# A change to a kernel

A Trainium2 kernel in raw Bass. Each change is traced through the code before it is run; then its result is given, and at the end why.

## The inputs

From the reference program:

~~~python
D_MODEL = 1024
BATCH = 1
SEQ = 256
DEPTH = 2
N_MIXERS = 4
EPS = 1e-6
MACARON_W = 0.5
D_FF = 2816
ROPE_BASE = 10000.0
REL_BUCKETS = 32
REL_MAX_DIST = 128
MLA_HEADS = 16
MLA_Q_RANK = 384
MLA_KV_RANK = 256
MLA_NOPE = 64
MLA_ROPE = 32
MLA_V = 64
MLA_Q_BLOCK = 128
RWKV_HEAD = 64
RWKV_HEADS = D_MODEL // RWKV_HEAD
RWKV_DECAY_LORA = 64
RWKV_A_LORA = 64
RWKV_GATE_LORA = 160
RWKV_GN_EPS = 64e-5
MOBA_HEADS = 16
MOBA_HEAD_DIM = D_MODEL // MOBA_HEADS
MOBA_BLOCK = 256
MOBA_TOPK = 3
MOBA_Q_CHUNK = 32
RET_HEADS = 4
RET_DK = D_MODEL // RET_HEADS
RET_DV = 2 * D_MODEL // RET_HEADS
RET_CHUNK = 128
RET_GN_EPS = 1e-5
DEPTH_2 = 1
CTX_LEN = 256
GRID_W = 64
MIX_WIDTH = D_MODEL
HY_WIDTH = MIX_WIDTH // 2
HG_WIDTH = MIX_WIDTH - HY_WIDTH
HG_HEADS = 4
HG_HEAD_DIM = HG_WIDTH // HG_HEADS
HY_ORDER = 2
HY_SHORT = 3
HY_BANDS = 16
HY_POS_DIM = 2 * HY_BANDS + 1
HY_FILTER_HIDDEN = 64
HY_DECAY_TARGET = 1e-2
HY_FAST_DECAY = 0.3
HY_SLOW_DECAY = 1.5
HY_WINDOW_SHIFT = 0.05
def setup_inputs(seed=0):
    out = dict(first_inputs(seed))
    for name, value in second_inputs(seed + 1).items():
        if name != "x":
            out[name + "_2"] = value
    return out
def setup_inputs(seed=0):
    import zlib
    import numpy as np
    out = dict(_drawn_inputs(seed))
    spreads = {}
    factors = {'mla_q_norm': 4.717,
     'rwkv_wd1': 4.492,
     'rwkv_wd2': 4.583,
     'rwkv_a0': 3.289,
     'rwkv_gn_b': 6.034,
     'ctx_2': 8.0,
     'c_ctx_2': 8.0,
     'norm1_g_2': 2.968,
     'hy_conv_b_2': 6.742,
     'hy_pos_b1_2': 3.593,
     'hy_freq1_2': 8.0,
     'hy_freq2_2': 8.0,
     'hy_norm_g_2': 4.83,
     'hg_lb_2': 6.098,
     'hg_norm_g_2': 6.924,
     'norm2_g_2': 5.123}
    for name, (base, spread) in spreads.items():
        noise = np.random.default_rng([zlib.crc32(name.encode()), seed]).standard_normal(out[name].shape)
        drawn = base * np.exp(spread * noise) if base else spread * noise
        out[name] = jnp.asarray(drawn.astype(out[name].dtype))
    for name, factor in factors.items():
        out[name] = (out[name] * factor).astype(out[name].dtype)
    return out
~~~

## The kernel

This version passes the check below. Parts that the changes do not touch are left out, as marked.

~~~python
from contextlib import ExitStack
import numpy as np
import concourse.bass as bass
from concourse import mybir
P = 128
D = 1024
KT = D // P
T = 256
TT = T // P
FF = 2816
FG = 256
NG = FF // FG
# ... lines 13 to 19 stand in the diff
NOPE, ROPE = 64, 32
QK = NOPE + ROPE
HD = 64
# ... lines 23 to 27 left out
GRID = 64
NE = 16
CAP = 2 * T // NE
EFF = 2048
# ... lines 32 to 38 stand in the diff
F32 = mybir.dt.float32
BF16 = mybir.dt.bfloat16
# ... lines 41 to 44 left out
def layout(sizes):
    at, out = 0, {}
# ... lines 47 to 58 left out
CON, NCON = layout([
# ... lines 60 to 66 left out
def shape_constants():
    con = np.zeros((P, NCON), np.float32)
# ... lines 69 to 81 left out
    for lev in range(NLEV):
# ... lines 83 to 122 left out
    first, last = np.log(1e-2) / 1.5, np.log(1e-2) / 0.3
# ... lines 124 to 214 left out
def build(nc, a, out):
    with ExitStack() as ctx:
# ... lines 217 to 219 left out
        def sem(name):
            if name not in sems:
                sems[name] = ctx.enter_context(nc.semaphore(name))
            return sems[name]
        ring = sb("ring", NRING * SLOT)
        xT = sb("xT", KT * T)
        hT_sq = sb("hT_sq", 2 * KT * T)
        hT, sq = hT_sq[:, 0:KT * T], hT_sq[:, KT * T:]
        vec = sb("vec", NVEC)
        con = sb("con", NCON)
# ... lines 230 to 232 left out
        coef = sb("coef", 64)
        rstd = sb("rstd", T)
        sil = sb("sil", 2 * T)
        hid = sb("hid", 2 * T)
        small = sb("small", 256)
        zeros = sb("zeros", 512, BF16)
        ARENA = 32368
# ... lines 240 to 244 left out
        ps = ctx.enter_context(nc.psum_tensor("ps", [P, 8, 512], F32))
        def v(name, i=0, n=1):
            o, _ = VEC[name]
            return vec[:, o + i:o + i + n]
# ... lines 249 to 251 left out
        def ar(off, n):
            assert off + n <= ARENA, (off, n)
            return arena[:, off:off + n]
        def tiles(ap, b=T):
            return ap.rearrange("p (a b) -> p a b", b=b)
        x3, h3, sq3 = (tiles(t[:, :]) for t in (xT, hT, sq))
# ... lines 258 to 260 left out
        ident, ones, blk = k("ident"), k("ones"), k("blk")
        def slot(seq):
            s = seq % NRING
            return ring[:, s * SLOT:(s + 1) * SLOT]
        def ada_slot(j):
            return tiles(ar(ADA0 + j * SLOT, SLOT), D)
        def acc(m):
            return ps[:, 2 + m // 2, (m % 2) * T:(m % 2 + 1) * T]
# ... lines 269 to 275 stand in the diff
            return ap.unsqueeze(1).to_broadcast([ap.shape[0], n, ap.shape[1]])
        m_c = tiles(ar(0, 6 * T))
        m_q = tiles(ar(1536, HEADS * T))
        m_k = tiles(ar(5632, HEADS * T))
        m_v = tiles(ar(9728, TT * D), D)
# ... lines 281 to 296 left out
        c_ab, c_ak, c_rb, c_rk, c_vs, c_bt, c_kt, c_y, c_t, c_tt = (
# ... lines 298 to 342 left out
        mix3 = h3
        y_c = tiles(ar(B1 + 8192, 3072))
        y_t = ar(B1 + 11264, 3072).rearrange("p (t c) -> p t c", t=TT)
        y_cc = tiles(ar(B1 + 4096, 1024), HYW)
# ... lines 347 to 379 stand in the diff
        block = ctx.enter_context(nc.Block())
        def slot_done(seq):
            if seq < 3:
                return "mla_in", 6
            if seq < 6:
# ... lines 385 to 406 left out
        def _(sp):
# ... lines 408 to 411 left out
            def tables():
                sp.dma_start(con[:, head:], a["con"][:, head:]).then_inc(sem("tables_landed"), 16)
                sp.dma_start(c_rows[:, D:], a["c_rows"][:, D:]).then_inc(sem("tables_landed"), 16)
            def ada_round(r, wait):
                for j in range(NADA):
                    if wait:
                        sp.wait_ge(sem("ada_used"), 4 * r - 3 + j)
                    sp.dma_start(ada_slot(j).rearrange("p a b -> p (a b)"), a["ada"][4 * r + j, :, :]) \
                        .then_inc(sem(f"ada_landed{j}"), 16)
            def ffn_group(t):
                sp.wait_ge(sem("gate_used"), t + 1)
                sp.dma_start(gate_w[:, :], a["ffn_gate"][t, :, :]).then_inc(sem("gate_landed"), 16)
                sp.wait_ge(sem("gate_up_ready"), 2 * t + 1)
                sp.dma_start(up_w[:, :], a["ffn_up"][t, :, :]).then_inc(sem("up_landed"), 16)
                sp.wait_ge(sem("down_used"), t + 1)
                sp.dma_start(down_w[:, :], a["ffn_down"][t, :, :]).then_inc(sem("down_landed"), 16)
# ... lines 428 to 432 left out
            def load(seq):
                if seq >= NRING:
# ... lines 435 to 442 stand in the diff
                if r == 0:
                    start()
            ffn(0)
            tables()
            for seq in range(SEQ_MLA, SEQ_RWKV):
# ... lines 448 to 452 left out
            sp.wait_ge(sem("rwkv_y"), KT)
            ffn(3, 0, 2)
            sp.wait_ge(sem("x_ready"), 5 * KT)
            for dst, name in ((big, "big"), (f_win, "win"), (f_pos, "pos_w"), (f_bias.rearrange("p a b -> p (a b)"), "hy_bias")):
                sp.dma_start(dst, a[name]).then_inc(sem("filter_landed"), 16)
            ffn(3, 2)
            for seq in range(SEQ_B2, SEQ_B2 + NRING):
# ... lines 460 to 490 stand in the diff
            def landed(seq):
                pe.wait_ge(sem(f"ring_landed{seq % NRING}"), 16 * (seq // NRING + 1))
            def norm(i):
                for kt in range(KT):
                    pe.wait_ge(sem("squares"), 4 * i + kt // 2 + 1)
                    last = mm(norm_sums(i), ones, sq3[:, kt, :], start=kt == 0, stop=kt == KT - 1)
                last.then_inc(sem("norm_sum"), 1)
            def h_part(i, kt):
                pe.wait_ge(sem("h_ready"), KT * (i - 1) + kt + 1)
            def open_banks(b0, signals=()):
                for b in range(4):
                    mm_ = mm(ps[:, b0 + b, :], zeros[:, 0:P], zeros[:, :], start=True, stop=False, skip_group_check=True)
                    if b < len(signals):
                        mm_.then_inc(sem(signals[b]), 1)
# ... lines 505 to 511 left out
                            pe.wait_ge(sem("gate_landed"), 16 * t + 16)
# ... lines 513 to 520 left out
                            pe.wait_ge(sem("up_landed"), 16 * t + 16)
# ... lines 522 to 545 left out
            def k_outer(out_of, seq0, rhs3, done, kts=range(KT), ready=None):
                for kt in kts:
# ... lines 548 to 551 left out
                    for m in range(KT):
                        last = mm(out_of(m), slot(seq0 + kt // 2)[:, (kt % 2) * D + m * P:(kt % 2) * D + (m + 1) * P],
                                  rhs3[:, kt, :], start=(kt == 0 and m % 2 == 0), stop=kt == KT - 1,
                                  skip_group_check=True)
# ... lines 556 to 559 left out
            def mla():
# ... lines 561 to 652 left out
                k_outer(acc, 8, m_o, "proj_slot")
            def heads(bank, lhs, rhs, start=True, stop=True):
                for kt in range(KT):
                    for r in (slice(0, 64), slice(64, 128)):
# ... lines 657 to 670 stand in the diff
                for n, (buf, o) in enumerate(((r_g, 0), (r_b, 64))):
                    pe.wait_ge(sem("rwkv_mix"), n + 1)
# ... lines 673 to 718 left out
                for p, (name, left, right) in enumerate(c_first):
                    for c in range(NCH):
# ... lines 721 to 729 left out
                        heads((4 * p + c) % 8, left[:, :, cut], k("i64") if right is None else right[:, :, cut]) \
                            .then_inc(sem("rw_first"), 1)
                for lev in range(1, 6):
                    n = 4 * (lev - 1)
                    for c in range(NCH):
# ... lines 735 to 748 stand in the diff
                    if c < NCH:
                        o = 2 + c % 2
                        heads(0, c_ak[c], c_vs[c], stop=c == 0)
# ... lines 752 to 763 left out
                        heads(1, c_tt[c], c_y[c]).then_inc(sem("rw_u"), 1)
                        pe.wait_ge(sem("rw_u_s"), c + 1)
                        if c < NCH - 1:
                            heads(4, c_bt[c], c_t[c], start=False).then_inc(sem("rw_ds"), 1)
                        heads(o, c_rb[c], c_t[c], start=False).then_inc(sem("rw_o"), 1)
# ... lines 769 to 802 left out
                    pe.wait_ge(sem("x_ready"), 6 * KT)
# ... lines 804 to 840 left out
            def hgrn():
                pe.wait_ge(sem("hg_gates"), 1)
                pe.wait_ge(sem("b2_evac"), len(B2_UNITS))
                pe.wait_ge(sem("hy_mixed"), 4)
# ... lines 845 to 882 left out
                for h in range(HGH):
                    o, e0 = half(2, h), slice(h * P, (h + 1) * P)
# ... lines 885 to 892 left out
                last.then_inc(sem("hg_out"), 1)
# ... lines 894 to 896 left out
                last.then_inc(sem("hg_out"), 1)
# ... lines 898 to 927 left out
            def hyena_back():
                pe.wait_ge(sem("hy_normed"), 1)
                for m in range(4):
                    for tt in range(TT):
                        last = tr(ps[:, 2 + m, tt * P:(tt + 1) * P], y_m[:, tt, m * P:(m + 1) * P], ident)
                    last.then_inc(sem("hy_back"), 1)
# ... lines 934 to 1011 stand in the diff
                                last = mm(ps[q:q + 32, 3, :], e_hT[:, i, 32 * n:32 * n + 32],
# ... lines 1013 to 1030 stand in the diff
            norm(0)
            ffn(0, 1)
            norm(1)
            mla()
            norm(2)
# ... lines 1036 to 1048 left out
            hgrn()
            b2_out()
# ... lines 1051 to 1062 stand in the diff
            def copy(dst, src):
                return f(dst, src, ACT.Copy)
# ... lines 1065 to 1067 left out
            def root(buf):
                n_root[0] += 1
                act.wait_ge(sem("root_in"), n_root[0])
                f(buf, buf, ACT.Sqrt).then_inc(sem("root_out"), 1)
            n_shift = [0]
            def norm(i, ready, src=x3, dst=h3, shift=None):
                if i >= 1:
                    act.wait_ge(sem("norm_sum"), i)
                for b in range(4):
                    if ready is not None:
                        act.wait_ge(sem("x_ready"), KT * (ready - 1) + 2 * b + 2)
                    f(sq3[:, 2 * b:2 * b + 2, :], src[:, 2 * b:2 * b + 2, :], ACT.Square).then_inc(sem("squares"), 1)
                root(rstd[:, :])
                if shift is not None:
                    for m in range(KT):
                        act.wait_ge(sem("h_scaled"), KT * n_shift[0] + m + 1)
                        f(dst[:, m, :], dst[:, m, :], ACT.Identity, bias=shift[:, m:m + 1]).then_inc(sem("h_ready"), 1)
                    n_shift[0] += 1
            def modulated(i, ready, layer, s):
                at = 72 * layer + 24 * s
# ... lines 1088 to 1095 left out
            def mla():
# ... lines 1097 to 1112 left out
                def exponentials(b):
# ... lines 1114 to 1117 left out
                    for hh in range(4):
                        f(m_p0[b % 2][:, hh, :], ps[:, s, hh * P:(hh + 1) * P], ACT.Exp, bias=st[:, 8 + hh:9 + hh],
                          scale=QK ** -0.5, accum_out=st[:, 16 + hh:17 + hh]).then_inc(sem("mla_exp"), 1)
                        f(m_p1[b % 2][:, hh, :], half(s + 1, hh), ACT.Exp, bias=st[:, 12 + hh:13 + hh],
                          scale=QK ** -0.5, accum_out=st[:, 20 + hh:21 + hh]).then_inc(sem("mla_exp"), 1)
# ... lines 1123 to 1134 left out
            def heads(bank):
                return tiles(ps[:, bank, :], HD)
# ... lines 1137 to 1178 left out
                    act.wait_ge(sem("rw_Y"), n + 1)
# ... lines 1180 to 1226 left out
            def hgrn():
# ... lines 1228 to 1235 left out
                act.wait_ge(sem("hg_out"), 1)
                copy(g_F[:, 0], two(ps[:, 2:4, :])).then_inc(sem("hg_os"), 1)
                act.wait_ge(sem("hg_os"), 1)
                f(sq3[:, 0:4, :], g_F[:, 0], ACT.Square).then_inc(sem("hg_os"), 1)
                root(g_F[:, 1])
            def hyena_step(u):
# ... lines 1242 to 1246 left out
                elif u == HY_TURN:
                    for i in range(6):
                        act.wait_ge(sem("hy_turned"), i + 1)
                        copy(y_t[:, i // 3, (i % 3) * HYW:(i % 3 + 1) * HYW], ps[:, 2 + i, :]).then_inc(sem("hy_rows"), 1)
# ... lines 1251 to 1256 left out
            def hyena_back():
                for m in range(4):
                    act.wait_ge(sem("hy_back"), m + 1)
# ... lines 1260 to 1292 stand in the diff
            modulated(0, None, 0, 0)
            ffn(0)
            modulated(1, 1, 0, 1)
            act.wait_ge(sem("tables_landed"), 32)
            f(c_rows[:, D:], c_rows[:, D:], ACT.Silu).then_inc(sem("c_ready"), 1)
# ... lines 1298 to 1310 left out
            norm(6, 6)
            norm(7, 7, shift=mods[:, 144:152])
            b2_in()
            hyena_back()
            hgrn()
# ... lines 1316 to 1324 stand in the diff
            pool.wait_ge(sem("h_ready"), 5 * KT)
            for c in range(NCH):
                for buf in (c_t[c], c_tt[c]):
                    nc.gpsimd.tensor_copy(buf, bcm(k("i64"), KT)).then_inc(sem("rw_ident"), 1)
        @block.vector
        def _(dve):
            n_order = [0]
            def done(ins):
                n_order[0] += 1
                ins.then_inc(sem("dve_order"), 1)
                dve.wait_ge(sem("dve_order"), n_order[0])
            tt_, ts, stt, cp = (nc.vector.tensor_tensor, nc.vector.tensor_scalar, nc.vector.scalar_tensor_tensor,
# ... lines 1337 to 1348 left out
            def norm(i, src, dst, scale, name="h_scaled"):
                dve.wait_ge(sem("norm_sum"), i + 1)
                inverse_root(ts(rstd[:, :], norm_sums(i), 1.0 / D, EPS, ALU.mult, ALU.add), rstd[:, :])
                for m in range(KT):
                    stt(out=dst[:, m, :], in0=src[:, m, :], scalar=scale[:, m:m + 1], in1=rstd[:, :], op0=ALU.mult, op1=ALU.mult) \
                        .then_inc(sem(name), 1)
            def scale_of(at, g, src=mods, to=0):
                done(stt(out=coef[:, to:to + 8], in0=src[:, at:at + 8], scalar=1.0, in1=g, op0=ALU.add, op1=ALU.mult))
            def gate_of(at, factor):
                done(ts(coef[:, 8:16], mods[:, at:at + 8], factor, None, ALU.mult))
            n_residual = [0]
            def residual(src=None, end=None):
                for m in range(KT):
                    if end and m in (0, 2, 4):
                        dve.wait_ge(sem("out_part"), 3 * n_residual[0] + m // 2 + 1)
                    elif end and m == 6:
                        dve.wait_ge(sem(end[0]), end[1])
                    stt(out=x3[:, m, :], in0=acc(m) if src is None else src(m), scalar=coef[:, 8 + m:9 + m],
                        in1=x3[:, m, :], op0=ALU.mult, op1=ALU.add).then_inc(sem("x_ready"), 1)
                n_residual[0] += 1
# ... lines 1369 to 1474 left out
            def heads(bank):
                return tiles(ps[:, bank, :], HD)
            def rwkv():
                dve.wait_ge(sem("h_ready"), 5 * KT)
# ... lines 1479 to 1550 left out
                        dve.wait_ge(sem("rw_Z"), 4 * (lev - 1) + c + 1)
# ... lines 1552 to 1577 left out
                before = n_order[0]
# ... lines 1579 to 1581 left out
                            op1=ALU.add).then_inc(sem("dve_order"), 1)
                    if m > 0:
                        dve.wait_ge(sem("dve_order"), before + m)
# ... lines 1585 to 1700 left out
                dve.wait_ge(sem("hg_out"), 2)
# ... lines 1702 to 1704 left out
                tt_(mix3[:, 4:8, :], o, g_g, ALU.mult).then_inc(sem("hg_mixed"), 1)
            def hyena():
                rows = T // GRID
# ... lines 1708 to 1731 left out
                        last = tt_((y_m if o else y_z)[:, tt, :], ps[:, 6 + tt, :], y_t[:, tt, HYW * (o + 1):HYW * (o + 2)], ALU.mult)
                    last.then_inc(sem("hy_z"), 1)
# ... lines 1734 to 1748 stand in the diff
                done(red(e_st[:, 2:4], e_aff, AXX, ALU.add))
# ... lines 1750 to 1808 stand in the diff
                at = site(layer, s)
                scale_of(at + 8, v("norm_g", 8 * (3 * layer + s), 8))
                norm(i, x3, h3, coef[:, 0:8])
# ... lines 1812 to 1854 left out
            scale_of(8, v("norm1_g", 0, 8), src=cmods, to=16)
            norm(8, ctx3, hc3, coef[:, 16:24])
            hyena()
            hgrn()
            gate_of(144 + 16, 1.0)
# ... lines 1860 to 1871 stand in the diff
    import concourse.bacc as bacc
# ... lines 1873 to 1883 left out
~~~

## The check

Each version is built for the chip and then run in the instruction-level simulator with its race detector on. The run must end, and the outputs must be finite and agree with the reference within bounds. A version can fail by a data race, a semaphore race, a deadlock, NaN or inf, wrong values, a read of memory that it has not written, or a refusal by the build. The simulator fills memory that was never written with NaN and refuses most reads of bytes that still belong to an earlier tile.

## Change 1, to the kernel above

~~~diff
--- before.py
+++ after.py
@@ -13,7 +13,6 @@
 NFFN = 4
 SLOT = 2048
 NRING = 4
-E_RING = 6
 NADA = 4
 EPS = 1e-6
 HEADS = 16
@@ -32,7 +31,7 @@
 SEQ_MLA = 0
 SEQ_RWKV = 12
 SEQ_B2 = 32
-SEQ_MOE = 52
+SEQ_END = 52
 PER_EXPERT = 12
 ADA_FIRST = 2
 N_MODS = 72 + 72 + 48
@@ -269,7 +268,7 @@
         def half(bank, m):
             return ps[:, bank + m // 2, (m % 2) * T:(m % 2 + 1) * T]
         def norm_sums(i):
-            return ps[:, 0 if i == 10 else 7, 0:T]
+            return ps[:, 7, 0:T]
         def bc(ap, n):
             return ap.unsqueeze(2).to_broadcast([ap.shape[0], ap.shape[1], n])
         def bcm(ap, n):
@@ -347,33 +346,36 @@
         y_ss = tiles(ar(B1 + 5120, 1024), HYW)
         y_z = y_m = tiles(ar(B1 + 16384, 1024), HYW)
         HY_CONV, HY_TURN, HY_FORWARD, HY_INVERSE, HY_NORM = 6, 10, (11, 14), (13, 16), 17
-        e_h = tiles(ar(0, TT * D), D)
-        e_aff = ar(2048, TT * NE).rearrange("p (t e) -> p t e", t=TT)
-        e_rank = ar(2080, TT * NE).rearrange("p (t e) -> p t e", t=TT)
-        e_tie = ar(2112, TT * NE).rearrange("p (t e) -> p t e", t=TT)
-        e_row = ar(2144, T)
-        e_st = ar(2400, 16)
-        e_cmp = tiles(ar(8432, 8 * T))
-        e_early = tiles(ar(2672, TT * T))
-        e_sel = ar(3184, TT * NE * CAP).rearrange("p (t e c) -> p t e c", t=TT, c=CAP)
-        e_rep = ar(4208, P)
-        e_diag = tiles(ar(4336, TT * NE * P), P)
-        e_back = tiles(ar(8432, NE * T))
-        e_x = tiles(ar(12528, KT * NE * CAP), NE * CAP)
-        e_four = [ar(off, TT * NE // 2 * P).rearrange("p (t e r c) -> p t e r c", t=TT, e=NE // 2, c=CAP) for off in (10480, 0)]
-        e_xe = tiles(ar(16624, KT * CAP), CAP)
-        e_s = ar(20976, 512)
-        e_h2 = ar(21488, 512)
-        e_hT = tiles(ar(22000, 512), P)
-        e_y = ar(22512, 512)
-        e_bk = ar(23024, T)
-        E_FIRST, E_SECOND = 4, 10
+        e_sel = ar(8192, TT * NE * CAP).rearrange("p (t e c) -> p t e c", t=TT, c=CAP)
+        e_aff = ar(9216, TT * NE).rearrange("p (t e) -> p t e", t=TT)
+        e_rank = ar(9248, TT * NE).rearrange("p (t e) -> p t e", t=TT)
+        e_tie = ar(9280, TT * NE).rearrange("p (t e) -> p t e", t=TT)
+        e_row = ar(9312, T)
+        e_st = ar(9568, 16)
+        e_early = tiles(ar(9600, TT * T))
+        e_cmp = tiles(ar(10112, 8 * T))
+        e_s = ar(10112, 512)
+        e_h2 = ar(10624, 512)
+        e_hT = tiles(ar(11136, 512), P)
+        e_y = ar(11648, 512)
+        e_xe = tiles(ar(12160, KT * CAP), CAP)
+        e_bk = ar(12416, T)
+        e_wide = ar(12672, TT * P).rearrange("p (t r c) -> p t r c", t=TT, c=CAP)
+        e_pick = tiles(ar(12928, TT * CAP), CAP)
+        e_h = tiles(ar(17152, TT * D), D)
+        e_gate = ar(31488, 512)
         o_row = e_h
-        def first_tokens(kt):
-            return ps[:, kt // 4, (kt % 4) * E_FIRST * CAP:(kt % 4 + 1) * E_FIRST * CAP]
-        def e_slot(j):
-            return (ring[:, 0:2 * SLOT], ring[:, 2 * SLOT:], ar(16880, 2 * SLOT), ar(ARENA - 4 * SLOT, 2 * SLOT),
-                    ar(ARENA - 2 * SLOT, 2 * SLOT), hT_sq[:, :])[j % E_RING]
+        e_slots = [ar(n, 2 * SLOT) for n in (0, 2 * SLOT, 13056, 19200, 19200 + 2 * SLOT, 19200 + 4 * SLOT)] \
+            + [ring[:, 0:2 * SLOT], ring[:, 2 * SLOT:], hT_sq[:, :]]
+        E_RING = len(e_slots)
+        E_LANDED = [(f"ada_landed{j}", 16 * (N_MODS // 8)) for j in range(NADA)] \
+            + [(f"ring_landed{j}", 4 * SEQ_END) for j in range(NRING)] + [("early_landed", 16)]
+        def spread_room(e):
+            return half(4, e) if e < 8 else half(2, e - 8) if e < 12 else half(4, e - 12)
+        def rows(tt):
+            return ps[:, 4 + 2 * tt:6 + 2 * tt, :]
+        def picked_room(e):
+            return ps[:, 1 if e == 0 else 2, 0:KT * CAP], ps[:, 1 if e == 0 else 2, T:2 * T]
         CTX_AT = 4
         FILTER_AT, FILTER_STEPS = 3, 7
         assert FILTER_AT + FILTER_STEPS == NG - 1
@@ -435,8 +437,10 @@
                     name, n = slot_done(seq - NRING)
                     sp.wait_ge(sem(name), n)
                 sp.dma_start(slot(seq), a["ring_w"][seq, :, :]).then_inc(sem(f"ring_landed{seq % NRING}"), 16)
-            def expert_load(e, j):
-                sp.dma_start(e_slot(j), a["experts"][PER_EXPERT * e + j, :, :]).then_inc(sem(f"pair_landed{j % E_RING}"), 16)
+            def expert_load(n):
+                if n >= E_RING:
+                    sp.wait_ge(sem("moe_slot"), n - E_RING + 1)
+                sp.dma_start(e_slots[n % E_RING], a["experts"][n, :, :]).then_inc(sem(E_LANDED[n % E_RING][0]), 16)
             sp.dma_start(c_rows[:, 0:D], a["c_rows"][:, 0:D]).then_inc(sem("c_landed"), 16)
             for r in range(ADA_FIRST):
                 ada_round(r, r > 0)
@@ -460,31 +464,25 @@
                 load(seq)
             sp.wait_ge(sem("filter_done"), 2)
             sp.dma_start(ctx3.rearrange("p a b -> p (a b)"), a["ctxT"]).then_inc(sem("ctx_landed"), 16)
-            for seq in range(SEQ_B2 + NRING, SEQ_MOE):
+            for seq in range(SEQ_B2 + NRING, SEQ_END):
                 load(seq)
-            sp.wait_ge(sem("hg_mixed"), 1)
-            for j in range(2, E_RING - 1):
-                expert_load(0, j)
-            for j in range(2):
-                sp.wait_ge(sem("proj_slot"), 8 + 2 * j + 2)
-                expert_load(0, j)
-            sp.wait_ge(sem("x_ready"), 8 * KT)
+            sp.wait_ge(sem("hy_mixed"), 4)
             sp.dma_start(e_early.rearrange("p a b -> p (a b)"), a["earlier"]).then_inc(sem("early_landed"), 16)
-            sp.wait_ge(sem("e_turned"), 2)
-            expert_load(0, E_RING - 1)
-            with sp.Fori(0, NE - 1) as e:
-                for j in range(E_RING, PER_EXPERT):
-                    sp.wait_ge(sem("moe_slot"), PER_EXPERT * e + (j - E_RING + 1))
-                    expert_load(e, j)
-                for j in range(E_RING):
-                    sp.wait_ge(sem("moe_slot"), PER_EXPERT * e + (PER_EXPERT - E_RING + j + 1))
-                    expert_load(e + 1, j)
-            for j in range(E_RING, PER_EXPERT):
-                sp.wait_ge(sem("moe_slot"), PER_EXPERT * (NE - 1) + j - E_RING + 1)
-                expert_load(NE - 1, j)
-            sp.wait_ge(sem("row_ready"), 1)
-            sp.dma_start(out.rearrange("(t p) n -> p t n", p=P), o_row).then_inc(sem("out_stored"), 16)
-            sp.wait_ge(sem("out_stored"), 16)
+            for n in range(2):
+                expert_load(n)
+            sp.wait_ge(sem("hg_out"), 1)
+            for n in range(2, 6):
+                expert_load(n)
+            for n in range(6, 8):
+                sp.wait_ge(sem("proj_slot"), 8 + 2 * (n - 6) + 2)
+                expert_load(n)
+            sp.wait_ge(sem("e_turned"), 3)
+            for n in range(8, PER_EXPERT * NE):
+                expert_load(n)
+            for tt in range(TT):
+                sp.wait_ge(sem("row_ready"), tt + 1)
+                sp.dma_start(out[tt * P:(tt + 1) * P, :], o_row[:, tt, :]).then_inc(sem("out_stored"), 16)
+            sp.wait_ge(sem("out_stored"), 16 * TT)
         @block.tensor
         def _(pe):
             mm, tr = nc.tensor.matmul, nc.tensor.transpose
@@ -657,14 +655,6 @@
                         last = mm(ps[r, bank, kt * HD:(kt + 1) * HD], lhs[r, kt, :], rhs[r, :] if len(rhs.shape) == 2 else rhs[r, kt, :],
                                   start=start and (stop or kt == 0), stop=stop, skip_group_check=True)
                 return last
-            def blocks(bank, lhs, rhs, to=None):
-                for kt in range(KT):
-                    for q in range(4) if to is None else (0, 2):
-                        r, i, j, o = (q, q % 2, q % 2, q) if to is None else (q, 1, 0, q + 1) if to == "below" else (q + 1, 0, 1, q)
-                        r, o = slice(32 * r, 32 * r + 32), slice(32 * o, 32 * o + 32)
-                        last = mm(ps[o, bank, kt * HD + 32 * j:kt * HD + 32 * j + 32], lhs[r, kt, 32 * i:32 * i + 32],
-                                  rhs[r, kt, 32 * j:32 * j + 32], start=True, stop=True, skip_group_check=True)
-                return last
             def rwkv():
                 pe.wait_ge(sem("rwkv_mix"), 1)
                 landed(12)
@@ -735,14 +725,14 @@
                         pe.wait_ge(sem("rw_T"), n + c + 1)
                         if lev == 1:
                             pe.wait_ge(sem("rw_first_a"), 9 + c)
-                        blocks(c, c_ab[c], c_t[c], "below" if lev == 5 else None).then_inc(sem("rw_Y"), 1)
+                        heads(c, c_ab[c], c_t[c]).then_inc(sem("rw_Y"), 1)
                     for c in range(NCH):
                         pe.wait_ge(sem("rw_Ys"), n + c + 1)
                         if lev == 1:
                             pe.wait_ge(sem("rw_first_d"), 17 + c)
                         if lev < 5:
-                            blocks(c, c_tt[c], c_y[c])
-                        blocks(4 + c, c_y[c], c_tt[c], "above" if lev == 5 else None).then_inc(sem("rw_Z"), 1)
+                            heads(c, c_tt[c], c_y[c])
+                        heads(4 + c, c_y[c], c_tt[c]).then_inc(sem("rw_Z"), 1)
                 pe.wait_ge(sem("rw_T"), 6 * NCH)
                 for c in range(NCH + 1):
                     cut = slice(c * CH, (c + 1) * CH)
@@ -934,78 +924,89 @@
             def b2_out():
                 pe.wait_ge(sem("hg_mixed"), 1)
                 k_outer(lambda m: half(0, m), 48, mix3, "proj_slot", kts=range(4, KT))
-            def gather(kt, out_, e0, e1):
+            def routing():
+                for kt in range(KT):
+                    h_part(9, kt)
+                    last = mm(ps[0:NE, 4, 0:T], v("rw", kt * NE, NE), h3[:, kt, :], start=kt == 0, stop=kt == KT - 1)
+                last.then_inc(sem("e_turned"), 1)
+                pe.wait_ge(sem("e_rows"), 1)
                 for tt in range(TT):
-                    last = mm(out_, e_h[:, tt, kt * P:(kt + 1) * P],
-                              e_sel[:, tt, e0:e1, :].rearrange("p e c -> p (e c)"), start=tt == 0, stop=tt == 1)
-                last.then_inc(sem("e_gathers"), 1)
-            def routing():
-                for tt in range(TT):
-                    for kt in range(KT):
-                        h_part(9, kt)
-                        last = tr(ps[:, 2 * tt + kt // 4, (kt % 4) * P:(kt % 4 + 1) * P], h3[:, kt, tt * P:(tt + 1) * P], ident)
+                    last = tr(ps[:, 5, tt * NE:(tt + 1) * NE], e_row[0:NE, tt * P:(tt + 1) * P], ident[0:NE, 0:NE])
                 last.then_inc(sem("e_turned"), 1)
                 for tt in range(TT):
                     for kt in range(KT):
-                        last = mm(ps[:, 4, tt * NE:(tt + 1) * NE], h3[:, kt, tt * P:(tt + 1) * P], v("rw", kt * NE, NE),
-                                  start=kt == 0, stop=kt == KT - 1)
+                        last = tr(ps[:, 2 * tt + kt // 4, (kt % 4) * P:(kt % 4 + 1) * P], h3[:, kt, tt * P:(tt + 1) * P], ident)
                 last.then_inc(sem("e_turned"), 1)
                 pe.wait_ge(sem("e_aff"), 2)
                 for tt in range(TT):
-                    last = tr(ps[0:NE, 5, tt * P:(tt + 1) * P], e_aff[:, tt, :], ident)
+                    last = tr(ps[0:NE, 6, tt * P:(tt + 1) * P], e_aff[:, tt, :], ident)
                 last.then_inc(sem("e_aff_t"), 1)
-                pe.wait_ge(sem("e_rows"), 3)
+                pe.wait_ge(sem("e_rows"), 4)
+                spread(range(0, 12))
+            def spread(es):
+                for e in es:
+                    if e >= 12:
+                        pe.wait_ge(sem("e_ranked"), e - 11)
+                    mm(spread_room(e), ident[0:NE, e:e + 1].to_broadcast([NE, P]), e_row[0:NE, :], start=True, stop=True) \
+                        .then_inc(sem("e_spread"), 1)
+            def picked(e):
+                pe.wait_ge(sem("moe_pick"), e + 1)
+                x_out, back_out = picked_room(e)
+                for kt in range(KT):
+                    for tt in range(TT):
+                        last = mm(x_out[:, kt * CAP:(kt + 1) * CAP], e_h[:, tt, kt * P:(kt + 1) * P], e_pick[:, tt, :],
+                                  start=tt == 0, stop=tt == 1)
+                last.then_inc(sem("moe_gather"), 1)
+                for tt in range(TT):
+                    last = tr(back_out[:, tt * P:(tt + 1) * P], e_wide[:, tt, :, :].rearrange("p r c -> p (r c)"), ident)
+                last.then_inc(sem("moe_back"), 1)
+            def along_rows(out_of, name_of):
+                for kt in range(KT):
+                    o = out_of(kt)
+                    last = mm(o, name_of(kt).to_broadcast([P, o.shape[0]]), ident, start=True, stop=True)
+                last.then_inc(sem("row_consts"), 1)
+            def experts():
+                def weights(n):
+                    name, before = E_LANDED[n % E_RING]
+                    pe.wait_ge(sem(name), before + 16 * (n // E_RING + 1))
+                    return e_slots[n % E_RING]
+                picked(0)
+                spread(range(12, NE))
                 for e in range(NE):
-                    if e == E_SECOND:
-                        pe.wait_ge(sem("e_select"), 1)
-                        for kt in range(KT):
-                            gather(kt, first_tokens(kt), 0, E_FIRST)
-                    mm(half(0, e), ident[0:NE, e:e + 1].to_broadcast([NE, P]), e_row[0:NE, :], start=True, stop=True) \
-                        .then_inc(sem("e_spread"), 1)
-            def way_back():
-                pe.wait_ge(sem("e_select"), 3 + 2 * P // CAP)
-                for e in range(NE):
-                    if e % 2 == 0 and e >= 4:
-                        pe.wait_ge(sem("e_back"), e // 2 - 1)
-                    for tt in range(TT):
-                        last = mm(half(2, e % 4)[:, tt * P:(tt + 1) * P],
-                                  e_four[e // (NE // 2)][:, tt, e % (NE // 2), :, :].rearrange("p r c -> p (r c)"),
-                                  e_diag[:, tt * NE + e, :], start=True, stop=True)
-                    if e % 2:
-                        last.then_inc(sem("e_gathers"), 1)
-                pe.wait_ge(sem("e_back"), NE // 2)
-            def experts():
-                def expert(e, first=False):
-                    def weights(j):
-                        pe.wait_ge(sem(f"pair_landed{j % E_RING}"), 16 * (PER_EXPERT // E_RING) * e + 16 * (j // E_RING + 1))
-                        return e_slot(j)
+                    n0 = PER_EXPERT * e
                     pe.wait_ge(sem("moe_x"), e + 1)
                     for part in range(2):
+                        if e == 0 and part == 1:
+                            pe.wait_ge(sem("moe_bk"), 1)
+                        if e == 1 and part == 0:
+                            pe.wait_ge(sem("row_consts_s"), 3)
                         for kt in range(KT):
                             if kt % 2 == 0:
-                                pair = weights(4 * part + kt // 2)
-                            w = pair[:, (kt % 2) * SLOT:(kt % 2 + 1) * SLOT]
+                                w = weights(n0 + 4 * part + kt // 2)
                             for n in range(4):
-                                last = mm(ps[32 * n:32 * n + 32, part, :], e_xe[:, kt, :], w[:, n * 512:(n + 1) * 512],
+                                last = mm(ps[32 * n:32 * n + 32, part, :], e_xe[:, kt, :],
+                                          w[:, (kt % 2) * SLOT + n * 512:(kt % 2) * SLOT + (n + 1) * 512],
                                           start=kt == 0, stop=kt == KT - 1, skip_group_check=True)
                             if kt % 2 == 1:
                                 last.then_inc(sem("moe_slot"), 1)
-                    if first:
-                        pe.wait_ge(sem("e_select"), 3)
-                        for kt in range(KT):
-                            if kt >= 4:
-                                pe.wait_ge(sem("e_gather"), KT + kt - 3)
-                            gather(kt, ps[:, 4 + kt % 4, 0:(NE - E_FIRST) * CAP], E_FIRST, NE)
-                        way_back()
-                        pe.wait_ge(sem("e_gather"), 2 * KT)
-                        open_banks(4)
                     pe.wait_ge(sem("moe_h"), e + 1)
                     for i in range(4):
                         last = tr(ps[:, 2, i * P:(i + 1) * P], e_h2[:, i * P:(i + 1) * P], ident)
                     last.then_inc(sem("moe_turned"), 1)
+                    if e == 0:
+                        along_rows(lambda kt: ps[64 * (kt // 4):64 * (kt // 4) + 64, 3, (kt % 4) * P:(kt % 4 + 1) * P],
+                                   lambda kt: coef[:, 8 + kt:9 + kt])
+                        along_rows(lambda kt: ps[:, kt // 4, (kt % 4) * P:(kt % 4 + 1) * P], lambda kt: v("final_g2", kt))
+                        for tt in range(TT):
+                            for kt in range(KT):
+                                mm(rows(tt)[:, kt // 4, (kt % 4) * P:(kt % 4 + 1) * P], x3[:, kt, tt * P:(tt + 1) * P], ident,
+                                   start=True, stop=True)
+                        pe.wait_ge(sem("row_consts_s"), 1)
                     pe.wait_ge(sem("moe_hT"), e + 1)
                     for n in range(4):
-                        w = weights(8 + n)
+                        if n == 2 and e < NE - 1:
+                            picked(e + 1)
+                        w = weights(n0 + 8 + n)
                         for i in range(4):
                             for nn in range(2):
                                 q = 64 * nn + 32 * (i % 2)
@@ -1013,18 +1014,16 @@
                                           w[:, i * D + nn * 512:i * D + (nn + 1) * 512],
                                           start=n == 0 and i < 2, stop=n == 3 and i >= 2, skip_group_check=True)
                         last.then_inc(sem("moe_slot"), 1)
+                    pe.wait_ge(sem("moe_bk"), e + 1)
                     pe.wait_ge(sem("moe_y"), e + 1)
-                    if first:
-                        pe.wait_ge(sem("e_back"), NE // 2 + 1)
-                    for i in range(4):
+                    for tt in range(TT):
                         for nn in range(2):
                             r = slice(64 * nn, 64 * nn + 64)
-                            last = mm(half(4, 4 * nn + i), e_y[r, i * P:(i + 1) * P], e_bk[r, :],
+                            last = mm(rows(tt)[:, nn, :], e_bk[r, tt * P:(tt + 1) * P], e_y[r, :],
                                       start=False, stop=True, skip_group_check=True)
-                    last.then_inc(sem("moe_o"), 1)
-                expert(0, first=True)
-                with pe.Fori(1, NE) as e:
-                    expert(e)
+                        if e == NE - 1:
+                            last.then_inc(sem("rows_ready"), 1)
+                    last.then_inc(sem("moe_o"), 1) if e < NE - 1 else None
             pe.wait_ge(sem("zeros"), 1)
             open_banks(2, ("gate_used", "gate_up_ready", "down_used"))
             pe.wait_ge(sem("start_landed"), 48)
@@ -1051,12 +1050,6 @@
             norm(9)
             routing()
             experts()
-            norm(10)
-            for tt in range(TT):
-                for kt in range(KT):
-                    h_part(10, kt)
-                    last = tr(ps[:, 2 * tt + kt // 4, (kt % 4) * P:(kt % 4 + 1) * P], h3[:, kt, tt * P:(tt + 1) * P], ident)
-            last.then_inc(sem("row_turned"), 1)
         @block.scalar
         def _(act):
             f = nc.scalar.activation
@@ -1260,33 +1253,45 @@
                     f(mix3[:, m, :], ps[:, 2 + m, 0:T], ACT.Copy, scale=v("hy_norm_g", m)).then_inc(sem("hy_mixed"), 1)
             def routing():
                 act.wait_ge(sem("e_turned"), 1)
-                copy(e_h, ps[:, 0:4, :].rearrange("p (t b) c -> p t (b c)", t=TT)).then_inc(sem("e_rows"), 1)
+                copy(e_row[0:NE, :], ps[0:NE, 4, 0:T]).then_inc(sem("e_rows"), 1)
                 act.wait_ge(sem("e_aff"), 1)
                 f(e_aff, e_aff, ACT.Exp).then_inc(sem("e_rows"), 1)
+                act.wait_ge(sem("e_turned"), 3)
+                copy(e_h, ps[:, 0:4, :].rearrange("p (t b) c -> p t (b c)", t=TT)).then_inc(sem("e_rows"), 1)
                 act.wait_ge(sem("e_aff_t"), 1)
-                copy(e_row[0:NE, :], ps[0:NE, 5, 0:T]).then_inc(sem("e_rows"), 1)
-                for kt in range(KT):
-                    act.wait_ge(sem("e_gathers"), 4 * (kt // 4) + 4)
-                    copy(e_x[:, kt, 0:E_FIRST * CAP], first_tokens(kt)).then_inc(sem("e_gather"), 1)
+                copy(e_row[0:NE, :], ps[0:NE, 6, 0:T]).then_inc(sem("e_rows"), 1)
+            def picked(e):
+                x_out, back_out = picked_room(e)
+                act.wait_ge(sem("moe_gather"), e + 1)
+                copy(e_xe, tiles(x_out, CAP)).then_inc(sem("moe_x"), 1)
+                act.wait_ge(sem("moe_back"), e + 1)
+                if e > 0:
+                    act.wait_ge(sem("moe_o"), e)
+                copy(e_bk, back_out).then_inc(sem("moe_bk"), 1)
             def experts():
-                def expert(e, first=False):
+                picked(0)
+                for e in range(NE):
                     act.wait_ge(sem("moe_slot"), PER_EXPERT * e + 4)
                     f(e_s, ps[:, 0, :], ACT.Silu).then_inc(sem("moe_silu"), 1)
-                    if first:
-                        for kt in range(KT):
-                            act.wait_ge(sem("e_gathers"), KT + kt + 1)
-                            copy(e_x[:, kt, E_FIRST * CAP:], ps[:, 4 + kt % 4, 0:(NE - E_FIRST) * CAP]).then_inc(sem("e_gather"), 1)
-                        for b in range(NE // 2):
-                            act.wait_ge(sem("e_gathers"), 2 * KT + b + 1)
-                            copy(e_back[:, 2 * b:2 * b + 2, :], ps[:, 2 + b % 2, :].rearrange("p (h t) -> p h t", t=T)) \
-                                .then_inc(sem("e_back"), 1)
+                    if e == NE - 1:
+                        f(e_st[:, 8:9], e_st[:, 4:5], ACT.Sqrt)
                     act.wait_ge(sem("moe_turned"), e + 1)
                     copy(e_hT, ps[:, 2, :].rearrange("p (i c) -> p i c", c=P)).then_inc(sem("moe_hT"), 1)
-                    act.wait_ge(sem("moe_slot"), PER_EXPERT * e + PER_EXPERT)
-                    copy(e_y, ps[:, 3, :]).then_inc(sem("moe_y"), 1)
-                expert(0, first=True)
-                with act.Fori(1, NE) as e:
-                    expert(e)
+                    if e == 0:
+                        act.wait_ge(sem("row_consts"), 1)
+                        copy(e_gate, ps[:, 3, :]).then_inc(sem("row_consts_s"), 1)
+                        act.wait_ge(sem("row_consts"), 2)
+                        copy(sil[:, :], ps[:, 0, :]).then_inc(sem("row_consts_s"), 1)
+                        copy(hid[:, :], ps[:, 1, :]).then_inc(sem("row_consts_s"), 1)
+                    if e < NE - 1:
+                        picked(e + 1)
+                for tt in range(TT):
+                    act.wait_ge(sem("rows_ready"), tt + 1)
+                    f(sq[:, tt * D:(tt + 1) * D].rearrange("p (b c) -> p b c", b=2), rows(tt), ACT.Square, scale=D ** -0.5,
+                      accum_out=e_st[:, 10 + tt:11 + tt]).then_inc(sem("row_sums"), 1)
+                for tt in range(TT):
+                    act.wait_ge(sem("row_vars"), tt + 1)
+                    f(e_st[:, 12 + tt:13 + tt], e_st[:, 12 + tt:13 + tt], ACT.Sqrt).then_inc(sem("row_roots"), 1)
             act.wait_ge(sem("c_landed"), 16)
             f(c_rows[:, 0:D], c_rows[:, 0:D], ACT.Silu).then_inc(sem("c_ready"), 1)
             act.wait_ge(sem("start_landed"), 48)
@@ -1316,9 +1321,6 @@
             norm(9, 8, shift=mods[:, 144 + 24:144 + 32])
             routing()
             experts()
-            norm(10, 9)
-            act.wait_ge(sem("row_turned"), 1)
-            copy(o_row, ps[:, 0:4, :].rearrange("p (t b) c -> p t (b c)", t=TT)).then_inc(sem("row_ready"), 1)
         @block.gpsimd
         def _(pool):
             nc.gpsimd.memset(zeros[:, :], 0.0).then_inc(sem("zeros"), 1)
@@ -1734,15 +1736,9 @@
                 dve.wait_ge(sem("hy_square"), 2)
                 inverse_root(ts(small[:, 208:210], small[:, 208:210], 1.0 / HYW, EPS, ALU.mult, ALU.add), small[:, 208:210])
                 tt_(y_m, y_m, bc(small[:, 208:210], HYW), ALU.mult).then_inc(sem("hy_normed"), 1)
-            def four_times(half_):
-                for r in range(P // CAP):
-                    cp(e_four[half_][:, :, :, r, :], e_sel[:, :, half_ * NE // 2:(half_ + 1) * NE // 2, :]) \
-                        .then_inc(sem("e_select"), 1)
-            def tokens(at):
-                cp(e_xe, e_x[:, :, at]).then_inc(sem("moe_x"), 1)
             def routing():
                 dve.wait_ge(sem("e_turned"), 2)
-                lg = ps[:, 4, 0:TT * NE].rearrange("p (t e) -> p t e", t=TT)
+                lg = ps[:, 5, 0:TT * NE].rearrange("p (t e) -> p t e", t=TT)
                 done(red(e_st[:, 0:2], lg, AXX, ALU.max))
                 tt_(e_aff, lg, bc(e_st[:, 0:2], NE), ALU.subtract).then_inc(sem("e_aff"), 1)
                 dve.wait_ge(sem("e_rows"), 2)
@@ -1750,59 +1746,58 @@
                 done(nc.vector.reciprocal(e_st[:, 4:6], e_st[:, 2:4]))
                 tt_(e_aff, e_aff, bc(e_st[:, 4:6], NE), ALU.mult).then_inc(sem("e_aff"), 1)
                 dve.wait_ge(sem("e_aff"), 2)
-                unit = e_y[:, 0:T]
+                unit = e_xe.rearrange("p a b -> p (a b)")
                 done(nc.vector.memset(unit, 1.0))
                 dve.wait_ge(sem("early_landed"), 16)
                 def select(e0, e1):
-                    before = n_order[0]
                     for e in range(e0, e1):
-                        dve.wait_ge(sem("e_spread"), min(2 * (e // 2) + 2, e1))
-                        if e >= e0 + 2:
-                            dve.wait_ge(sem("dve_order"), before + e - e0 - 1)
+                        dve.wait_ge(sem("e_spread"), e + 1)
+                        if e >= 2:
+                            dve.wait_ge(sem("e_ranked"), e - 1)
                         for tt in range(TT):
                             n = (tt + 1) * P
                             cmp = e_cmp[:, 4 * (e % 2) + 2 * tt:4 * (e % 2) + 2 * tt + 2, :]
-                            stt(out=cmp[:, 0, :], in0=half(0, e), scalar=e_aff[:, tt, e:e + 1], in1=unit, op0=ALU.is_gt,
+                            stt(out=cmp[:, 0, :], in0=spread_room(e), scalar=e_aff[:, tt, e:e + 1], in1=unit, op0=ALU.is_gt,
                                 op1=ALU.mult, accum_out=e_rank[:, tt, e:e + 1])
-                            last = stt(out=cmp[:, 1, 0:n], in0=half(0, e)[:, 0:n], scalar=e_aff[:, tt, e:e + 1],
+                            last = stt(out=cmp[:, 1, 0:n], in0=spread_room(e)[:, 0:n], scalar=e_aff[:, tt, e:e + 1],
                                        in1=e_early[:, tt, 0:n], op0=ALU.is_equal, op1=ALU.mult,
                                        accum_out=e_tie[:, tt, e:e + 1])
-                        last.then_inc(sem("dve_order"), 1)
-                    n_order[0] += e1 - e0
-                    dve.wait_ge(sem("dve_order"), n_order[0])
+                        last.then_inc(sem("e_ranked"), 1)
+                    dve.wait_ge(sem("e_ranked"), e1)
                     done(tt_(e_rank[:, :, e0:e1], e_rank[:, :, e0:e1], e_tie[:, :, e0:e1], ALU.add))
                     for tt in range(TT):
                         last = tt_(e_sel[:, tt, e0:e1], bcm(k("iota"), e1 - e0), bc(e_rank[:, tt, e0:e1], CAP), ALU.is_equal)
-                    last.then_inc(sem("e_select"), 1)
-                select(0, E_FIRST)
-                select(E_FIRST, E_SECOND)
-                dve.wait_ge(sem("e_gather"), KT)
-                tokens(slice(0, CAP))
-                select(E_SECOND, NE)
+                    done(last)
+                select(0, 1)
+                pick(0)
+                select(1, NE)
+            def pick(e):
+                cp(e_pick, e_sel[:, :, e, :])
                 for tt in range(TT):
-                    tt_(e_diag[:, tt * NE:(tt + 1) * NE, :], bcm(ident, NE), bc(e_aff[:, tt, :], P), ALU.mult)
-                dve.wait_ge(sem("e_select"), 3)
-                four_times(0)
+                    last = ts(e_wide[:, tt], bcm(e_sel[:, tt, e, :], P // CAP), e_aff[:, tt, e:e + 1], None, ALU.mult)
+                last.then_inc(sem("moe_pick"), 1)
             def experts():
-                back = e_back.rearrange("p a b -> p (a b)")
-                def gated(e):
-                    dve.wait_ge(sem("moe_slot"), PER_EXPERT * e + 4)
-                    cp(e_bk, back[:, bass.ds(T * e, T)])
+                for e in range(NE):
                     dve.wait_ge(sem("moe_slot"), PER_EXPERT * e + 8)
                     dve.wait_ge(sem("moe_silu"), e + 1)
                     tt_(e_h2, e_s, ps[:, 1, :], ALU.mult).then_inc(sem("moe_h"), 1)
-                dve.wait_ge(sem("moe_slot"), 8)
-                dve.wait_ge(sem("moe_silu"), 1)
-                tt_(e_h2, e_s, ps[:, 1, :], ALU.mult).then_inc(sem("moe_h"), 1)
-                tokens(slice(CAP, 2 * CAP))
-                dve.wait_ge(sem("e_gather"), 2 * KT)
-                four_times(1)
-                dve.wait_ge(sem("e_back"), NE // 2)
-                cp(e_bk, back[:, 0:T]).then_inc(sem("e_back"), 1)
-                with dve.Fori(1, NE - 1) as e:
-                    gated(e)
-                    tokens(bass.ds(CAP * e + CAP, CAP))
-                gated(NE - 1)
+                    if e < NE - 1:
+                        dve.wait_ge(sem("moe_back"), e + 1)
+                        pick(e + 1)
+                    if e == 0:
+                        dve.wait_ge(sem("row_consts_s"), 1)
+                    dve.wait_ge(sem("moe_slot"), PER_EXPERT * (e + 1))
+                    tt_(e_y, ps[:, 3, :], e_gate, ALU.mult).then_inc(sem("moe_y"), 1)
+                for tt in range(TT):
+                    dve.wait_ge(sem("row_sums"), tt + 1)
+                    ts(e_st[:, 12 + tt:13 + tt], e_st[:, 10 + tt:11 + tt], EPS, None, ALU.add).then_inc(sem("row_vars"), 1)
+                for tt in range(TT):
+                    dve.wait_ge(sem("row_roots"), tt + 1)
+                    done(nc.vector.reciprocal(e_st[:, 12 + tt:13 + tt], e_st[:, 12 + tt:13 + tt]))
+                    for nn, g in enumerate((sil, hid)):
+                        last = stt(out=o_row[:, tt, nn * 512:(nn + 1) * 512], in0=rows(tt)[:, nn, :],
+                                   scalar=e_st[:, 12 + tt:13 + tt], in1=g[:, :], op0=ALU.mult, op1=ALU.mult)
+                    last.then_inc(sem("row_ready"), 1)
             def site(layer, s):
                 return 72 * layer + 24 * s
             def modulated(i, layer, s, factor):
@@ -1860,12 +1855,9 @@
             mixed(2, lambda m: half(0, m))
             scale_of(144 + 32, v("norm2_g", 0, 8))
             norm(9, x3, h3, coef[:, 0:8])
+            gate_of(144 + 40, 1.0)
             routing()
             experts()
-            gate_of(144 + 40, 1.0)
-            dve.wait_ge(sem("moe_o"), NE)
-            residual(lambda m: half(4, m))
-            norm(10, x3, h3, v("final_g2", 0, 8), name="h_ready")
 INPUTS = ("con", "big", "win", "earlier", "vec", "xT", "ctxT", "c_rows", "ada", "ffn_gate", "ffn_up", "ffn_down",
           "ring_w", "experts", "pos_w", "hy_bias")
 def kernel(**inputs):
~~~

### Trace

1. Hunks in order.
   - Constants: `E_RING` leaves the top, and `SEQ_MOE` becomes `SEQ_END` (52).
   - `norm_sums` is always bank 7.
   - Arena views of the `e_` buffers move. Nine `e_slots` are formed with `E_LANDED` semaphores, plus `spread_room`, `rows` and `picked_room`.
   - SP: `expert_load(n)` is a flat ring over 192 loads. The early table is issued sooner, and output goes out in two DMAs.
   - PE: `blocks` is removed in favour of `heads`. Routing, `spread`, `picked`, row constants and experts are rewritten and unrolled.
   - PE tail, ACT and DVE: `norm(10)` goes. ACT and DVE take new routing, `picked`/`pick`, expert and row-norm code. `gate_of` moves before `routing()`.

2. Arena arithmetic, with CAP = 2·256/16 = 32.
   - `e_sel` 8192–9216, `e_aff`/`e_rank`/`e_tie` to 9312, `e_row` to 9568, `e_st` to 9584, `e_early` 9600–10112, `e_cmp` 10112–12160.
   - `e_s`, `e_h2`, `e_hT` and `e_y` fill 10112–12160, so they lie on `e_cmp`.
   - `e_xe` 12160–12416, `e_bk` to 12672, `e_wide` to 12928, `e_pick` to 12992.
   - Slots are 0–8192, 13056–17152 and 19200–31488. `e_h` is 17152–19200, and `e_gate` ends at 32000, below 32368.
   - Nothing runs out of bounds. The one overlap among live small buffers is `e_cmp` with the expert buffers, taken up in step 8.

3. `blocks` to `heads`. Levels 1 to 5 now multiply whole 64-wide heads. Products that were formed as 32-blocks become full products on the same banks, with the same `rw_Y`/`rw_Z` counts. The evacuations are mostly left out, so the numerics cannot be closed from the print. No new semaphore appears there.

4. Landing semaphores. `E_LANDED` starts at 16·(192/8) = 384 for `ada_landed`: 48 rounds of 16 are 768 only if there are 48 rounds. `a["ada"][4 * r + j]` supplies 4 slots per round, and N_MODS is 72+72+48 = 192. With SLOT 2048 = 2·D, a slot holds two 1024-wide tiles; 192 modulation columns times 8 k-tiles are 1536 tiles of 128, which is 192 slots of 8 tiles, or 48 rounds if each tile is its own block. If instead a slot carries 16 blocks of 128, the count is 96 slots, 24 rounds and 384.
   - Correction: a slot is [128, 2048], which is 16 blocks, so 192·8/16 = 96 slots, 24 rounds, 384. The constant agrees.
   - `ring_landed`: 52/4 = 13 loads of 16 make 208 = 4·52. That agrees.

5. `early_landed`. SP issues `a["earlier"]` with +16, then n = 8 on the same semaphore after `e_turned` 3. DVE runs `dve.wait_ge(sem("early_landed"), 16)`. Can load 8 help meet this wait? SP never waits for `early_landed`, and n = 8 is below `E_RING` = 9, so there is no `moe_slot` wait. The Trainium skill's DMA page warns that two DMAs in flight on one semaphore can fill each other's count. The early DMA goes out much sooner, on `hy_mixed` 4, so in practice it has landed, but nothing printed proves it. This stands as a possible semaphore fault.

6. Spread and ranking over PSUM.
   - PE writes `spread_room(e)`: e = 0 is bank 4 columns 0–255, and e = 1 is bank 4 columns 256–511. `spread(range(0, 12))` issues 0 to 11 with no wait between them.
   - DVE waits `dve.wait_ge(sem("e_spread"), e + 1)`. For e = 0 it reads bank 4 once the count is 1, while PE may be writing e = 1 into bank 4.
   - The removed wait was `min(2 * (e // 2) + 2, e1)`, which held until both halves of a bank were written.
   - The Trainium skill's PSUM page says TensorE writing and VectorE reading one bank and quadrant collide, even at disjoint columns.
   - Does something else hold PE back? For e below 12, nothing. For e = 12 the wait is `e_ranked` 1, and the write goes to bank 4 half 0, while DVE may be reading e = 1 from half 1. So the bank conflict is open in both places.

7. The `unit` vector.
   - DVE sets `unit = e_xe.rearrange("p a b -> p (a b)")` to 1.0 and uses it as `in1=unit` in every rank `stt`.
   - The order is `select(0, 1)`, `pick(0)`, `select(1, NE)`. `pick(0)` ends with `then_inc(sem("moe_pick"), 1)`.
   - PE's `picked(0)` waits `moe_pick` 1, runs 16 short matmuls into bank 1 and raises `moe_gather`.
   - ACT's `picked(0)` waits `moe_gather` 1 and runs `copy(e_xe, tiles(x_out, CAP))`, which overwrites 12160–12416.
   - Is this held until `select(1, NE)` ends? ACT waits for `moe_gather` only. PE's `picked(0)` comes before `spread(range(12, NE))`, so it sees no `e_ranked` value either. DVE waits for nothing ACT raises after the copy.
   - Trips: at e = 1 DVE probably still reads ones. By a middle trip such as e = 8, `in1` may be gathered token values, so ranks become sums of tokens. e = 15 needs `e_spread` 16, which PE issues only after `picked(0)`.
   - Thus ACT's write and DVE's reads of the same bytes have no edge between them. The old program kept `unit` in `e_y`, first overwritten only after expert 0's down matmuls.

8. `e_cmp` against `e_s`. ACT writes `f(e_s, ps[:, 0, :], ACT.Silu)` after `moe_slot` 4. PE reaches that after `spread` 15, which needs only `e_ranked` 4. DVE at e = 14 writes `e_cmp` index 0 and 1, bytes of `e_s`. No wait orders them, so this is a second SBUF race. `e_h2` and `e_y` are written by DVE itself after its own wait for `e_ranked` at 16, and `e_hT` follows `moe_h`, so those close.

9. Remaining places.
   - `picked(e + 1)` writes bank 2 after `moe_hT` e+1, when ACT has read the turned block. That closes.
   - `e_bk` is rewritten only after `moe_o` e. That closes.
   - Row sums start from x·ident with `start=True`, and experts add with `start=False` on the same columns. With two groups opened per bank by `start=True`, the columns are written once each before any add, so clearing bits at the fourth start leaves earlier columns to be overwritten by the next add if the whole bank is cleared. What `start` becomes there is not printed, so this is left open.
   - Deadlock: `spread` 12–15 needs ranks 1–4, whose spreads precede them. DVE `select(0, 1)` needs only `e_spread` 1. No cycle appears.

10. Weighing. The forecast is a data race. The `e_xe` overwrite during `select(1, NE)` is unordered on every schedule and lands in the middle of its reads. The bank 4 conflict precedes it, and the `e_s` overlap follows. The shared `early_landed` wait comes earlier in the program but depends on how strictly increments from one queue are judged, so a semaphore race is the second choice. Wrong ranks would follow if no detector spoke.

Verdict before the run: it fails with a data race (chance of passing: 3 in 100).

### Result

The version failed with a semaphore race.

~~~text
SemaphoreRace: PE (I-5410) waits for semaphore $114 ring_landed0 >= 208, which can be met by SP (I-366) (incremented it to 208) and also by SP (I-380) (incremented it to 224): on hardware the wait may pass after either.
~~~

## Trying a fix

PE I-5410 waits for `ring_landed0` at 208 = 4·52, which is `landed(48)`. SP I-366 is load 48. I-380, reaching 224, is `expert_load(4)`, which shares that semaphore and follows only `hg_out` 1; the wait likely lies in left-out code after it. The new `E_LANDED` sharing set this off. The same slip hits load 5 on `ring_landed1`, load 6 on `ring_landed2` (`proj_slot` 10 precedes slot 50's wait) and load 8 on `early_landed`. Each load must follow the older wait: `proj_slot` n + 5 and `e_ranked` 1 supply that without new semaphores. Hidden faults are mended too: steps 6 to 8 (banks, `unit`, `e_s`), step 9's four `start=True` per bank, and the `e_xe` copy beside transposes into its bank.

~~~diff
--- before.py
+++ after.py
@@ -472,10 +472,11 @@
                 expert_load(n)
             sp.wait_ge(sem("hg_out"), 1)
-            for n in range(2, 6):
+            for n in range(2, 4):
                 expert_load(n)
-            for n in range(6, 8):
-                sp.wait_ge(sem("proj_slot"), 8 + 2 * (n - 6) + 2)
+            for n in range(4, 8):
+                sp.wait_ge(sem("proj_slot"), n + 5)
                 expert_load(n)
             sp.wait_ge(sem("e_turned"), 3)
+            sp.wait_ge(sem("e_ranked"), 1)
             for n in range(8, PER_EXPERT * NE):
                 expert_load(n)
@@ -947,5 +948,5 @@
                 for e in es:
                     if e >= 12:
-                        pe.wait_ge(sem("e_ranked"), e - 11)
+                        pe.wait_ge(sem("e_ranked"), e - 10 - e % 2)
                     mm(spread_room(e), ident[0:NE, e:e + 1].to_broadcast([NE, P]), e_row[0:NE, :], start=True, stop=True) \
                         .then_inc(sem("e_spread"), 1)
@@ -1001,5 +1002,5 @@
                             for kt in range(KT):
                                 mm(rows(tt)[:, kt // 4, (kt % 4) * P:(kt % 4 + 1) * P], x3[:, kt, tt * P:(tt + 1) * P], ident,
-                                   start=True, stop=True)
+                                   start=kt % 4 == 0, stop=False, skip_group_check=True)
                         pe.wait_ge(sem("row_consts_s"), 1)
                     pe.wait_ge(sem("moe_hT"), e + 1)
@@ -1263,5 +1264,5 @@
             def picked(e):
                 x_out, back_out = picked_room(e)
-                act.wait_ge(sem("moe_gather"), e + 1)
+                act.wait_ge(sem("moe_back"), e + 1)
                 copy(e_xe, tiles(x_out, CAP)).then_inc(sem("moe_x"), 1)
                 act.wait_ge(sem("moe_back"), e + 1)
@@ -1272,4 +1273,6 @@
                 picked(0)
                 for e in range(NE):
+                    if e == 0:
+                        act.wait_ge(sem("e_ranked"), NE)
                     act.wait_ge(sem("moe_slot"), PER_EXPERT * e + 4)
                     f(e_s, ps[:, 0, :], ACT.Silu).then_inc(sem("moe_silu"), 1)
@@ -1747,10 +1750,10 @@
                 tt_(e_aff, e_aff, bc(e_st[:, 4:6], NE), ALU.mult).then_inc(sem("e_aff"), 1)
                 dve.wait_ge(sem("e_aff"), 2)
-                unit = e_xe.rearrange("p a b -> p (a b)")
+                unit = e_gate[:, 0:T]
                 done(nc.vector.memset(unit, 1.0))
                 dve.wait_ge(sem("early_landed"), 16)
                 def select(e0, e1):
                     for e in range(e0, e1):
-                        dve.wait_ge(sem("e_spread"), e + 1)
+                        dve.wait_ge(sem("e_spread"), 2 * (e // 2) + 2)
                         if e >= 2:
                             dve.wait_ge(sem("e_ranked"), e - 1)
~~~

`proj_slot` 9 to 12 put loads 4 to 7 after the waits for slots 48 to 51, and `e_ranked` 1 follows the `early_landed` wait. No added wait closes a cycle: ranks 0 to 3 need spreads already issued. `e_gate` is first overwritten after `moe_h` 1, so `unit` survives the ranking. Left-out arena lifetimes may still conflict with loads 2 and 3, now issued at `hg_out` 1, and the level products in `heads` are unseen. A pass is somewhat more likely than not. Chance of passing: 57 in 100.

The patched version passed the check.

The passing run confirms that the patched version ends with right values; it was not run on a chip. The patch cures the fault by order: loads 4 and 5 give up their early issue at `hg_out` 1, load 6 waits for `proj_slot` 11 in place of 10, and load 8 now also waits for the first rank. "Each load must follow the older wait" is stricter than the rule: a load ordered after the increments which that wait counted would be safe too. That PE's older wait lies after `hg_out` was a guess at left-out lines, and that `proj_slot` 9 to 12 follow the waits for slots 48 to 51 also rests on lines left out of `k_outer` and of the code before `b2_out`. The bank, `unit`, `e_s` and `start` hunks were not tested alone, so none is proven needed. `moe_gather` now has no waiter and could go.

## Why change 1 failed

The rule that decides the case: an increment that a wait did not count is safe if it is ordered after the wait, or after the increments that the wait counted. Load 4, issued at `hg_out` 1, was ordered neither after PE's older wait nor after the increments of load 48 that this wait counted. Before the change the expert loads counted on their own `pair_landed` semaphores.

On a chip (not run): the Trainium skill's DMA page says engine completions of two in-flight DMAs on one semaphore can fill each other's count, so PE could read a part of slot 48 not yet landed.

The trace in hindsight. Step 4 went wrong. It checked only the bases, "`ring_landed`: 52/4 = 13 loads of 16 make 208 = 4·52. That agrees", and did not ask whether every older wait on those semaphores had passed. Step 5 asked just that for `early_landed`, but its question was not carried over to the ring names.

Step 9's first close holds for the turned block only. It missed that PE transposes into `back_out` while ACT, released by `moe_gather`, may read `x_out` in the same bank. Step 9 also counted "two groups opened per bank" where `(kt % 4) * P` opens four. What it left open the Trainium skill's PSUM page settles if `start=True` sets `first_mm`: each one clears the whole bank's bits on the quadrants written, so the later adds would overwrite three of the four parts. The patched version starts only where `kt % 4 == 0`.

Steps 6 to 8 name pairs that no printed wait orders, and the patched version mends them, but the failing run stopped at the semaphore race and shows none of them. Step 10's "on every schedule" says more than step 7 showed: the pair is unordered, but where the overwrite lands in the reads depends on the schedule. Step 10 also ranked the data race above the semaphore race.

To carry over. When a change reuses an older DMA semaphore for new loads, matching the base count is not enough: for each reused name, find the last old wait and the line that keeps the first new DMA from issuing until that wait has passed, or until the DMAs that it counts are known to have landed.
